# A change to a kernel

A Trainium2 kernel in raw Bass. Each change is traced through the code before it is run; then its result is given, and at the end why.

## The inputs

From the reference program:

~~~python
D_MODEL = 1024
BATCH = 1
SEQ = 512
DEPTH = 1
CHUNK = 64
N_HEADS_A = 4
HEAD_DIM_A = 64
WIDTH_A = N_HEADS_A * 2 * HEAD_DIM_A
Q_BLOCK = 128
N_HEADS_B = 8
HEAD_DIM_B = 64
WIDTH_B = N_HEADS_B * HEAD_DIM_B
N_PREV_CHUNKS = 8
REL_CLIP = 128
IN_COLS = 3 * WIDTH_A + 3 * WIDTH_B + 2 * D_MODEL
N_EXPERTS = 32
TOP_K = 4
D_FF = 1024
SWIGLU_ALPHA = 1.702
SWIGLU_LIMIT = 7.0
EXPERT_BLOCK = 128
DEEPNORM_ALPHA = (2 * DEPTH) ** 0.25
DEEPNORM_BETA = (8 * DEPTH) ** -0.25
LN_EPS = 1e-5
HEAD_DIM = D_MODEL // 16
NSA_HEADS = 6
NSA_KV_GROUPS = 2
NSA_HPG = NSA_HEADS // NSA_KV_GROUPS
CMP_BLOCK = 32
CMP_STRIDE = 16
CMP_HIDDEN = 2 * HEAD_DIM
SLC_BLOCK = 64
SLC_TOPN = 16
WINDOW = 512
NSA_QBLOCK = 64
FORCE_BONUS = 1000.0
NEG_BIG = -1e30
LB_FLOOR = 1e-30
SB_HEADS = 4
SB_QBLOCK = 128
HG_HEADS = 6
HG_KDIM = HEAD_DIM
HG_VDIM = HEAD_DIM
HG_CHUNK = 64
NUM_BUCKETS = 32
MAX_DISTANCE = 128
D_NSA = NSA_HEADS * HEAD_DIM
D_KV = NSA_KV_GROUPS * HEAD_DIM
D_SB = SB_HEADS * HEAD_DIM
def setup_inputs(seed=0):
    out = dict(first_inputs(seed))
    for name, value in second_inputs(seed + 1).items():
        if name != "x":
            out[name + "_2"] = value
    return out
def setup_inputs(seed=0):
    import zlib
    import numpy as np
    out = dict(_drawn_inputs(seed))
    spreads = {}
    factors = {'b_gate': 8.0,
     'lambda_q1': 24.477,
     'lambda_k1': 3.869,
     'lambda_q2': 4.906,
     'lambda_k2': 6.718,
     'subln_w': 5.452,
     'rel_bias': 8.0,
     'w_branch_b': 3.459,
     'b_router': 8.0,
     'b_exp_in': 8.0,
     'b_exp_out': 8.0,
     'cmp_pos_2': 8.0,
     'w_ck1_2': 5.547,
     'w_ck2_2': 5.529,
     'hg_norm_w_2': 5.943,
     'rel_bias_2': 5.089,
     'ln_b_2': 2.667}
    for name, (base, spread) in spreads.items():
        noise = np.random.default_rng([zlib.crc32(name.encode()), seed]).standard_normal(out[name].shape)
        drawn = base * np.exp(spread * noise) if base else spread * noise
        out[name] = jnp.asarray(drawn.astype(out[name].dtype))
    for name, factor in factors.items():
        out[name] = (out[name] * factor).astype(out[name].dtype)
    return out
~~~

## The kernel

This version passes the check below. Parts that the changes do not touch are left out, as marked.

~~~python
import math
import concourse.bass as bass
from concourse import mybir
from contextlib import ExitStack
F32 = mybir.dt.float32
BF16 = mybir.dt.bfloat16
F32R = mybir.dt.float32r
I32 = mybir.dt.int32
U32 = mybir.dt.uint32
ALU = mybir.AluOpType
ACT = mybir.ActivationFunctionType
AX = mybir.AxisListType
ds = bass.ds
P = 128
D = 1024
S = 512
NT = S // P
NK = D // P
NEG = -1e30
BEYOND = 3e38
LN_EPS = 1e-5
# ... lines 22 to 24 left out
HD = 64
WA = 512
NE, TOPK, FF = 32, 4, 1024
# ... lines 28 to 33 left out
C_ID, C_GT, C_LT, C_ONE, C_IOTA, C_DIST, C_P, C_END = 0, 128, 256, 384, 512, 640, 1152, 1160
# ... lines 35 to 46 left out
NEAR = 1 << NEAR_LEVELS
# ... lines 48 to 61 left out
    def sb(self, name, shape, dt=F32):
        return self.stack.enter_context(self.nc.sbuf_tensor(f"{self.name}_{name}", shape, dt))
    def overlaid(self, name, shape):
        return overlaid(self.nc, self.stack, f"{self.name}_{name}", shape)
    def sem(self, name):
        if self.spent is None:
            return self.stack.enter_context(self.nc.semaphore(f"{self.name}_{name}"))
        self.spent.append(self.nc.alloc_semaphore(f"{self.name}_{name}"))
        return self.spent[-1]
    def block(self):
        return self.stack.enter_context(self.nc.Block())
# ... lines 73 to 75 left out
        self.done = {n: 0 for n in names}
    def __getitem__(self, name):
        return self.sems[name]
    def counted(self, **counts):
        for name, count in counts.items():
            self.done[name] += count
def statistics(nc, k, i, halves=(0, 1)):
    for c in halves:
        nc.vector.bn_stats(k.stats[:, i, 6 * c:6 * c + 6], k.x[:, i, 512 * c:512 * c + 512])
class Split:
    def __init__(self, hi, lo, whole=None):
        self.hi, self.lo, self.whole = hi, lo, whole
# ... lines 88 to 90 left out
    nc.tensor.matmul(out, lhs.hi, rhs.hi, start=start, stop=False)
    nc.tensor.matmul(out, lhs.hi, rhs.lo, start=False, stop=False)
    return nc.tensor.matmul(out, lhs.lo, rhs.hi, start=False, stop=stop)
# ... lines 94 to 98 left out
NORM_SEMS = ("gain_in", "shift_in", "var_ready", "std_ready", "normed", "transposed", "copied", "hi_copied", "saved")
# ... lines 100 to 107 left out
        self.nc, self.k, self.x, self.mv = nc, k, x, st.sb("mv", [P, NT, 2])
        self.ve, self.std, self.r, self.t = (st.sb(a, [P, NT]) for a in ("ve", "std", "r", "t"))
    def variance(self, dve, a, b):
        for i in range(a, b):
            self.nc.vector.bn_aggr(self.mv[:, i, :], self.k.stats[:, i, :])
        dve.drain()
        return self.nc.vector.tensor_scalar(self.ve[:, a:b], self.mv[:, a:b, 1], LN_EPS, None, ALU.add)
# ... lines 115 to 117 left out
        nc, ve, r, t = self.nc, self.ve[:, a:b], self.r[:, a:b], self.t[:, a:b]
# ... lines 119 to 134 left out
    def scaled(self, i, part=slice(0, D)):
# ... lines 136 to 148 left out
        gain_in, shift_in, var_ready, std_ready, normed, transposed, copied, hi_copied = (k.norm[x] for x in NORM_SEMS[0:8])
        if save is not None:
            saved, saves = k.norm["saved"], k.norm.done["saved"]
        block = st.block()
        @block.sync
        def _(sp):
            if ahead is not None:
                load_ahead(sp, k, ahead)
            if save is not None:
                for i in range(NT):
                    sp.wait_ge(normed, n * NT + i + 1)
                    sp.dma_start(save[i * P:(i + 1) * P, :], x[:, i, :]).then_inc(saved, 16)
                sp.wait_ge(saved, saves + 16 * NT)
            if following:
                sp.wait_ge(normed, (n + 1) * NT)
                load_norm(sp, k, *following)
        @block.vector
        def _(dve):
            if done < NT:
                rows.variance(dve, done, NT).then_inc(var_ready, 1)
                dve.wait_ge(std_ready, stds + 1)
                rows.inverse(dve, done, NT)
            if done == 0:
                dve.wait_ge(gain_in, 16 * n + 16)
                dve.wait_ge(shift_in, 16 * n + 16)
            for i in range(done, NT):
                rows.row(dve, i).then_inc(normed, 1)
            if x_t is not None:
                for c in range(NK):
                    dve.wait_ge(hi_copied, n * NK + c + 1)
                    split_lower(nc.vector, k.bank[c % 4][:, :], x_t.hi[:, c, :], x_t.lo[:, c, :]).then_inc(copied, 1)
        @block.scalar
        def _(act):
            if done < NT:
                act.wait_ge(var_ready, stds + 1)
                rows.deviation(done, NT).then_inc(std_ready, 1)
            if x_t is not None:
                for c in range(NK):
                    act.wait_ge(transposed, n * NK + c + 1)
                    nc.scalar.copy(x_t.hi[:, c, :], k.bank[c % 4][:, :]).then_inc(hi_copied, 1)
        if x_t is not None:
            @block.tensor
            def _(pe):
                for c in range(NK):
                    if c >= 4:
                        pe.wait_ge(copied, n * NK + c - 3)
                    for i in range(NT):
                        if c == 0:
                            pe.wait_ge(normed, n * NT + i + 1)
                        last = nc.tensor.transpose(k.bank[c % 4][:, i * P:(i + 1) * P],
                                                   x[:, i, c * P:(c + 1) * P], k.ident)
                    last.then_inc(transposed, 1)
    k.norm.counted(normed=NT, std_ready=1, saved=16 * NT if save is not None else 0)
# ... lines 202 to 205 left out
COLUMN_SEMS = ("rows_landed", "cols_ps", "cols_ready", "scaled", "taken", "hi", "lo", "late_hi", "late_lo")
# ... lines 207 to 216 left out
        rows_in, cols, full = st.sb("norm_rows", [2 * NK, P]), st.sb("norm_cols", [P, 2 * NK]), st.sb("full", [P, 3, S])
        offset = st.sb("offset", [P, NT])
# ... lines 219 to 222 left out
        rows_landed, cols_ps, cols_ready, scaled, taken, v_hi, v_lo, unit_hi, unit_lo = (
            k.columns[a] for a in COLUMN_SEMS)
        v_ps, next_hi = st.sem("v_ps"), st.sem("next_hi")
        norm = RowNorm(nc, k, st, k.x)
        gain_in, shift_in, var_ready, std_ready, normed, transposed, copied, hi_copied = (
            k.norm[n] for n in NORM_SEMS[0:8])
        block = st.block()
# ... lines 230 to 399 left out
    k.norm.counted(normed=NT, std_ready=1)
    k.columns.counted(rows_landed=32, cols_ps=1, cols_ready=1, scaled=NT + 1, taken=NK, hi=4, lo=4, late_hi=2, late_lo=2)
# ... lines 402 to 409 left out
NORM_LAG, TURN_LAG, VALUE_LAG, RING = 1, 2, 3, 4
TURNED, WEIGHED, PROJECTED, FIRST_PROJECTED = (4, 5), 6, 7, (7, 2)
class Pairs:
    def __init__(self, units, items, mixed=False):
        self.units, self.items, self.per_unit, self.mixed = units, items, len(items), mixed
# ... lines 415 to 429 left out
    b.update((name, k.attention[name]) for name in ATTENTION_SEMS)
# ... lines 431 to 484 left out
                    last = nc.tensor.matmul(to[:, it["cols"]], pt[:, 0, j * P:(j + 1) * P], it["v"](u, 0, j),
                                            start=j == 0, stop=j == len(blocks) - 1)
# ... lines 487 to 489 left out
                        last = nc.tensor.matmul(to[HD * m:HD * m + HD, it["cols"]], it["v"](u, m, j),
                                                pt[0:rows, m, cols], start=it["first"] and j == 0,
                                                stop=it["last"] and j == it["weighs"][-1][0])
# ... lines 493 to 512 left out
                nc.vector.tensor_tensor(e, pair_scores(k, t, keys), it["bias"](u), ALU.add)
# ... lines 514 to 540 left out
                    nc.vector.tensor_tensor(l[:, 1:2], l[:, 1:2], it["scale"](u, 1), ALU.mult)
# ... lines 542 to 604 left out
        block = st.block()
        @block.vector
        def _(dve):
            dve.wait_ge(k.band_table_in, 16)
            nc.vector.memset(table[0:HD, :, S - HD:S], NEG)
def wait_carrier(engine, carrier):
    engine.tensor_tensor(carrier[:, 0:1], carrier[:, 1:2], carrier[:, 1:2], ALU.add)
UNIT_SEMS = ("w0_in", "w1_in", "w_hi", "w_split", "projected", "evacuated", "v_hi", "v_lo", "v_ps", "v_sb")
# ... lines 613 to 624 left out
        done = 0 if first is None else 1
# ... lines 626 to 637 left out
        w0_in, w1_in, w_hi, w_split, projected, evacuated, v_hi, v_lo, v_ps, v_sb = (k.units[x] for x in UNIT_SEMS)
# ... lines 639 to 650 left out
        block = st.block()
# ... lines 652 to 654 left out
        def _(sp):
            for u in range(split, units):
                if beside is not None and u == 2:
                    following(sp)
                if u == 1 and len(v_rows):
                    sp.wait_ge(v_ps, vp0 + len(v_rows))
                if u >= 2:
                    sp.wait_ge(projected, projected0 + (u - 1) * projections)
                for dma in load(sp, u, raw[u % 2]):
                    dma.then_inc(w_in[u % 2], 16)
            if following is not None and beside is None:
                sp.wait_ge(projected, projected0 + units * projections)
                following(sp)
        @block.gpsimd
        def _(pool):
            for u in range(split, units):
                for n in range(projections):
                    pool.wait_ge(w_hi, split0 + u * projections + n + 1)
                    split_lower(nc.gpsimd, raw[u % 2][:, n, :, :], upper[u % 2][:, n, :, :],
                                lower[u % 2][:, n, :, :]).then_inc(w_split, 1)
# ... lines 675 to 787 left out
    k.attention.counted(scored=items.n, out_copied=2 * units)
    k.units.counted(w0_in=loads * ((units + 1) // 2 - done), w1_in=loads * (units // 2 - (split - done)),
                    w_split=(units - split) * projections, projected=(units - done) * projections, evacuated=2 * units,
                    v_hi=NT if early else 0, v_ps=len(v_rows), v_sb=len(v_rows))
def attention_item(i, keys, q, kt, bias, v, scale, first=True, last=True):
# ... lines 793 to 797 left out
def first_attention_stage(nc, name, k, w, first_q, first_k, bias, scale, copy_out, upper_out=None, mixed=False,
                          following=None, projected_values=False, first=None, opened=False, prepare=None):
# ... lines 800 to 816 left out
        heads_stage(nc, name, k, load, 2, Pairs(4, items, mixed), v, q, copy_out, upper_out, keys=kt,
                    following=following, projected_values=projected_values, first=first, opened=opened, prepare=prepare)
HEADS_SEMS = ("ready", "transposed", "sum_ready", "std_ready", "weight_in", "weight_ready", "tile_out")
# ... lines 820 to 825 left out
        ready, transposed, sum_ready, std_ready, weight_in, weight_ready, tile_out = (
            k.heads[x] for x in HEADS_SEMS)
# ... lines 828 to 840 left out
        block = st.block()
        @block.sync
        def _(sp):
            if heads:
                with nc.allow_non_contiguous_dma(reason="a column of weights"):
                    sp.dma_start(wcol[:, :], weight).then_inc(weight_in, 16)
            if ahead is not None:
                ahead(sp)
# ... lines 849 to 936 left out
    k.heads.counted(transposed=tiles, ready=1 if heads else 0)
# ... lines 938 to 954 left out
        w_hi, w_lo, first_lo = st.sem("w_hi"), st.sem("w_lo"), st.sem("first_lo")
        FIRST = (slice(0, NK), slice(NK, 16), BRANCHES)
        full, zeros = st.sb("expert_biases", [96, 2 * FF]), st.sb("zeros", [P, D])
        bias_in, zero_ready, mixed_zeroed = (st.sem(x) for x in ("bias_in", "zero_ready", "mixed_zeroed"))
        block = st.block()
# ... lines 960 to 979 left out
        def _(pool):
            def split(p, f):
                for n, part in enumerate((GATES, BRANCHES)):
                    pool.wait_ge(w_hi, f * 2 + n + 2)
                    split_lower(nc.gpsimd, raw[p][:, part, :], upper[p][:, part, :], w[p].lo[:, part, :])\
                        .then_inc(w_lo, 1)
            split(1, 1)
            with pool.Fori(1, NK // 2) as q:
                for p in range(2):
                    split(p, q * 2 + p)
# ... lines 990 to 1088 left out
OUTPUT_SEMS = ("w0_in", "w1_in", "w0_hi", "m_hi", "m_lo", "w_hi", "w_lo", "product", "added")
# ... lines 1090 to 1102 left out
    o, norm, stds = k.output.done["w0_in"], k.norm.done["normed"] // NT, k.norm.done["std_ready"]
    with Stage(nc, name) as st:
        rows = RowNorm(nc, k, st, x)
        gain_in, shift_in, var_ready, std_ready, normed = (k.norm[n] for n in NORM_SEMS[0:5])
# ... lines 1107 to 1113 left out
        _, w1_in, _, m_hi, m_lo, w_hi, w_lo, product, added = (k.output[n] for n in OUTPUT_SEMS)
        block = st.block()
        @block.sync
        def _(sp):
            sp.dma_start(raw1[:, :, :], column_tiles(w_dram, 512, 512)).then_inc(w1_in, 16)
            if also is not None:
                also(sp)
            if save is not None:
                for i in range(READY):
                    sp.wait_ge(normed, norm * NT + i + 1)
                    sp.dma_start(save[i * P:(i + 1) * P, :], x[:, i, :]).then_inc(saved, 16)
                for c, part in enumerate(LAST_PARTS):
                    sp.wait_ge(normed, norm * NT + READY + c + 1)
                    sp.dma_start(save[READY * P:S, part], x[:, READY, part]).then_inc(saved, 16)
                sp.wait_ge(saved, saves + 16 * NT + 16)
        @block.scalar
        def _(act):
            for t in range(split, NK):
                if z is not None:
                    nc.scalar.activation(sg[:, t - split, :], gate_bank(k, t), ACT.Sigmoid).then_inc(z.sg, 1)
            for t in range(split, NK):
                if z is not None:
                    act.wait_ge(z.gated, t + 1)
                nc.scalar.copy(m.hi[:, t, :], m_t[:, t, :]).then_inc(m_hi, 1)
            act.wait_ge(w1_in, 16 * o + 16)
            for t in range(NK):
                nc.scalar.copy(w[1].hi[:, t, :], raw1[:, t, :]).then_inc(w_hi, 1)
            for i in range(groups):
                act.wait_ge(var_ready, stds + i + 1)
                rows.deviation(i, i + 1).then_inc(std_ready, 1)
# ... lines 1144 to 1200 left out
    k.output.counted(w0_in=1)
    k.norm.counted(std_ready=READY)
PIECES, INNER = 12, 8
LOADED, SPLIT = 8, 4
SUM_BANKS = (0, 1, 2, 3), (6, 7, 4, 5)
# ... lines 1206 to 1209 left out
def route_stage(nc, k, A, r):
    n0, t0, v0 = k.norm.done["normed"] // NT, k.norm.done["std_ready"], k.norm.done["saved"]
    with Stage(nc, "route", k.spent) as st:
# ... lines 1213 to 1216 left out
        pick, full = st.sb("pick", [P, NT, TOPK, NE]), st.sb("full", [96, D])
# ... lines 1218 to 1231 left out
        before = st.sb("before", [P, MAX_BLOCKS, NE], BF16)
        rest, places, isnone = (st.sb(n, [P, MAX_BLOCKS]) for n in ("rest", "places", "isnone"))
        total, weighted = st.sb("total", [P, 2], I32), st.sb("weighted", [P, NT, TOPK, NE])
# ... lines 1235 to 1237 left out
        gain_in, shift_in, var_ready, std_ready, normed, transposed, copied, hi_copied, saved = (
# ... lines 1239 to 1245 left out
        block = st.block()
# ... lines 1247 to 1269 left out
        def _(pool):
            nc.gpsimd.iota(token_no[:, :], pattern=[[P, NT], [0, TOPK]], base=1,
                           channel_multiplier=1).then_inc(token_no_ready, 1)
            pool.wait_ge(weights_ready, 1)
            nc.gpsimd.tensor_tensor(weighted[:, :, :, :], pick[:, :, :, :],
                                    r.weight[:, :, :].unsqueeze(3).to_broadcast([P, NT, TOPK, NE]), ALU.mult)
            pool.drain()
            for c in range(1, TOPK):
                nc.gpsimd.tensor_tensor(weighted[:, :, 0, :], weighted[:, :, 0, :], weighted[:, :, c, :], ALU.add)
                pool.drain()
            nc.gpsimd.tensor_copy(r.share[:, :, :, :], weighted[:, :, 0:1, :].to_broadcast([P, NT, 3, NE]))
# ... lines 1281 to 1327 left out
        def _(act):
# ... lines 1329 to 1343 left out
            for i in range(NT):
                last = nc.scalar.activation(r.weight[:, i, :], top[:, i, 0:TOPK], ACT.Exp, bias=nmax[:, i:i + 1],
                                            accum_out=wsum[:, i:i + 1])
# ... lines 1347 to 1471 left out
    k.norm.counted(normed=NT, std_ready=1, saved=16 * NT)
    k.split.counted(lo_ready=1, hi_ready=1)
def experts_stage(nc, k, A, r):
    with Stage(nc, "moe", k.spent) as st:
        ring, lower, piece_in = r.ring, r.lower, r.piece_in
# ... lines 1477 to 1481 left out
        second_hi, second_lo = (k.x_parts.lo[:, 4 + 2 * n:6 + 2 * n, :].rearrange("p a (b t) -> p (a b) t", t=P)
# ... lines 1483 to 1486 left out
        y, row_f, onehot = r.y, st.sb("row_f", [P, 1]), k.x_parts.hi[:, 2, :]
        r.mixed_in = [st.sem(f"mixed{i}_in") for i in range(NT)]
        used, hi_ready, lo_ready = st.sem("used"), st.sem("hi_ready"), st.sem("lo_ready")
        x_ps, x_hi_ready, x_lo_ready, sel_ready = (st.sem(n) for n in ("x_ps", "x_hi_ready", "x_lo_ready", "sel_ready"))
        g_ready, u_ready, sg_ready, a_ready = (st.sem(n) for n in ("g_ready", "u_ready", "sg_ready", "a_ready"))
# ... lines 1492 to 1499 stand in the diff
        w2 = A["w_in_2"][0]
        def close_lower(engine, h):
            part = slice(2 * h, 2 * h + 2)
            split_lower(engine, k.ahead[:, part, :], r.up[:, part, :], k.ahead_lower[:, part, :])
        def at(q, p, scale, offset=0):
            return scale * p + offset if q is None else q * (2 * scale) + (scale * (2 + p) + offset)
# ... lines 1506 to 1513 left out
        def each_pair(eng, iteration, last, before=None):
# ... lines 1515 to 1530 left out
        def _(sp):
            def expert(j):
                return sp.value_load(r.expert_i[0:1, ds(j, 1)], min_val=0, max_val=NE - 1)
            def load(e, s, n, h):
                sp.wait_ge(used, n + 1)
                sp.dma_start(ring[s][:, :, :], weight_piece(A, e, h)).then_inc(piece_in[s], 16)
# ... lines 1537 to 1545 left out
            def last(rest):
# ... lines 1547 to 1554 left out
                        .then_inc(r.close_in[h], 16)
                    sp.dma_start(k.ahead[:, part, 3 * P:4 * P], column_tiles(w2, KW2)[:, part, :]).then_inc(r.close_in[h], 16)
# ... lines 1557 to 1562 stand in the diff
            def gather(p, j):
                nc.gpsimd.tensor_copy(tok[:, p:p + 1], r.token[:, ds(j, 1)])
# ... lines 1565 to 1568 left out
            def scatter(j, evacuated, done):
                pool.wait_ge(y_sb, evacuated)
                nc.gpsimd.tensor_copy(dst[:, :], r.row[:, ds(j, 1)])
# ... lines 1572 to 1576 left out
                pool.sem_inc(y_free, 1)
# ... lines 1578 to 1582 left out
            def before():
                for p in range(2):
                    nc.gpsimd.indirect_dma_start(
                        out=rows_in[p][:, :], out_offset=None, in_=k.h1[:, :],
# ... lines 1587 to 1594 stand in the diff
        def _(pe):
            def transpose_rows(p, loads):
# ... lines 1597 to 1603 left out
            def add_bias(p, bank):
                for c in range(2):
                    cols = 512 * (bank + c)
                    nc.tensor.matmul(k.bank[bank + c][:, :], sel[p][:, :], r.bias[:, cols:cols + 512],
                                     start=True, stop=False)
            def products(n, s, h, bank, hi, lo, biased=True, halves=(0, 1), counted=True):
                u, pair = h % SPLIT, h % 4
                pe.wait_ge(lo_ready, n + 1)
                for t in range(2):
                    f = 2 * pair + t
                    for c in halves:
                        to, cols = k.bank[bank + c][:, :], slice(512 * c, 512 * c + 512)
# ... lines 1616 to 1621 left out
            def transpose_half(half, ready):
                pe.wait_ge(a_ready, ready)
# ... lines 1624 to 1654 left out
            def last_products(rest, n, halves, counted=False):
                return products(rest * PIECES + (LAST + n), slot(0, 0, n), INNER + n, 4, a_hi, a_lo, biased=False,
                                halves=halves, counted=counted)
# ... lines 1658 to 1660 left out
            def row_product(i, c):
                to, hot, half = k.bank[SUM_BANKS[c][i]][:, :], onehot[:, i * P:(i + 1) * P], slice(512 * c, 512 * c + 512)
                nc.tensor.matmul(to, hot, r.y_lower[:, half], start=False, stop=False)
                return nc.tensor.matmul(to, hot, y_rest[:, half], start=False, stop=True)
            def last(rest):
# ... lines 1666 to 1683 left out
                pe.wait_ge(sums_ready, 3)
                for i in range(NT):
                    row_product(i, 0).then_inc(summed, 1)
                pe.wait_ge(sums_ready, 4)
# ... lines 1688 to 1694 stand in the diff
                    last_share = nc.tensor.transpose(k.bank[4][0:96, i * P:(i + 1) * P],
                                                     r.share[:, i, :, :].rearrange("p g e -> p (g e)"), k.ident)
# ... lines 1697 to 1701 left out
        def _(act):
            def tokens_hi(ready, hi=x_hi):
                for half in range(2):
                    act.wait_ge(x_ps, ready + half)
                    nc.scalar.copy(hi[:, 4 * half:4 * half + 4, :], k.bank[6 + half][:, :]).then_inc(x_hi_ready, 1)
            def output(done, free, j):
                act.wait_ge(used, done)
                act.wait_ge(y_free, free)
                for c in range(2):
                    nc.scalar.activation(y[:, 512 * c:512 * c + 512], k.bank[4 + c][:, :], ACT.Copy,
                                         scale=r.slot_weight[:, ds(j, 1)]).then_inc(y_sb, 1)
            def activations_hi(half, ready):
                act.wait_ge(a_ps, ready)
                nc.scalar.copy(a_hi[:, 4 * half:4 * half + 4, :], k.bank[6 + half][:, :]).then_inc(a_hi_ready, 1)
            def upper_part(s, h, loads, free):
# ... lines 1717 to 1719 left out
                nc.scalar.copy(upper[h % SPLIT][:, :, :], ring[s][:, :, :]).then_inc(hi_ready, 1)
            def gate_sigmoids(done, free):
# ... lines 1722 to 1724 left out
                for half in range(2):
                    nc.scalar.activation(sg2[half][:, :], k.bank[half][:, :], ACT.Sigmoid, scale=SWI).then_inc(sg_ready, 1)
# ... lines 1727 to 1747 left out
            def last(rest):
# ... lines 1749 to 1754 left out
                for h in range(4):
                    if h % 2 == 0:
# ... lines 1757 to 1767 stand in the diff
            def tokens_lo(ready, hi=x_hi, lo=x_lo):
                for half in range(2):
                    part = slice(4 * half, 4 * half + 4)
                    dve.wait_ge(x_hi_ready, ready + half)
                    nc.vector.tensor_tensor(lo[:, part, :].rearrange("p t n -> p (t n)"), k.bank[6 + half][:, :],
                                            hi[:, part, :].bitcast(F32).rearrange("p t n -> p (t n)"),
                                            ALU.subtract).then_inc(x_lo_ready, 1)
            def before():
                dve.drain().then_inc(y_free, 1)
            def select(j, p):
                nc.vector.tensor_scalar(sel[p][:, :], k.const[0:96, C_P + 1:C_P + 2].to_broadcast([96, P]),
                                        r.expert[0:96, ds(j, 1)], None, ALU.is_equal).then_inc(sel_ready, 1)
            def gated(half, ready):
                dve.wait_ge(sg_ready, ready)
# ... lines 1782 to 1790 left out
            def activations_lo(half, ready):
                part = slice(4 * half, 4 * half + 4)
                dve.wait_ge(a_hi_ready, ready)
                nc.vector.tensor_tensor(a_lo[:, part, :].rearrange("p t n -> p (t n)"), k.bank[6 + half][:, :],
                                        a_hi[:, part, :].bitcast(F32).rearrange("p t n -> p (t n)"),
                                        ALU.subtract).then_inc(a_lo_ready, 1)
# ... lines 1797 to 1800 left out
            def iteration(q, p):
# ... lines 1802 to 1828 left out
                if first:
# ... lines 1830 to 1832 left out
                    split_lower(nc.vector, k.bank[4][LOWER_SHARE, :], share_t[LOWER_SHARE, :], share_t[LOWER_SHARE, :])\
                        .then_inc(sums_ready, 1)
            def last(rest):
# ... lines 1836 to 1839 left out
                for half in range(2):
                    activations_lo(half, rest * 2 + 3 + half)
# ... lines 1842 to 1848 stand in the diff
                                                   row_f[:, 0:1], float(-P * i), ALU.subtract, ALU.is_equal)
                done.then_inc(sums_ready, 1)
                def output_rest(c):
                    half = slice(512 * c, 512 * c + 512)
                    dve.wait_ge(y_sb, rest * 2 + (3 + c))
# ... lines 1854 to 1872 stand in the diff
    m, t0 = k.norm.done["normed"] // NT, k.norm.done["std_ready"]
    h0, l0, c0, p0, q0 = (k.split.done[a] for a in ("hi_ready", "lo_ready", "copied", "projected", "w_in"))
    d0, e0 = k.heads.done["ready"], k.heads.done["transposed"]
    u0, u1 = k.units.done["w0_in"] + 96, k.units.done["w1_in"] + 32
    with Stage(nc, "combine", k.spent) as st:
# ... lines 1878 to 1881 left out
        full, offset = st.sb("full", [P, 3, S]), st.sb("offset", [P, NT])
        rows_in, cols = st.sb("norm_rows", [2 * NK, P]), st.sb("norm_cols", [P, 2 * NK])
        nat_in, nat_lo = st.sem("nat_in"), st.sem("nat_lo")
        rows_landed, cols_ps, cols_ready, scaled, taken, _, _, nat_hi, _ = (k.columns[a] for a in COLUMN_SEMS)
        rows0, ps0, ready0, scaled0, taken0, _, _, nat0, _ = (k.columns.done[a] for a in COLUMN_SEMS)
        w1 = [st.sb(f"w1{a}", [P, 16, P]) for a in range(2)]
        src = [r.ring[2][:, a, :].rearrange("p (g t) -> p g t", g=2) for a in range(2)]
        blk = [r.ring[3][:, a, 0:32 * N_CMP].rearrange("p (l g n) -> p l g n", l=16, g=2) for a in range(2)]
# ... lines 1890 to 1895 left out
        hid_ps, arg_ready, tanh_ready, hid_ready, cmp_ps, blocks = (
            k.heads[a] for a in ("ready", "sum_ready", "std_ready", "weight_ready", "transposed", "tile_out"))
# ... lines 1898 to 1906 stand in the diff
            sp.dma_start(nat[:, :, P:NW], column_tiles(w2, VW2, Z2 - VW2)).then_inc(nat_in, 16)
# ... lines 1908 to 1913 left out
            with nc.allow_non_contiguous_dma(reason="positions by feature"):
# ... lines 1915 to 1929 stand in the diff
                for i in range(NT):
                    last = nc.tensor.transpose(k.bank[CLOSE_TURNED[c % 4]][:, i * P:(i + 1) * P],
# ... lines 1932 to 1945 stand in the diff
                if f in (1, 3):
# ... lines 1947 to 1950 left out
            for i in range(NT):
                for f in range(NK):
                    last = split_product(nc, k.bank[4 + i][:, 0:NW], k.x_parts[:, f, i * P:(i + 1) * P], w_nat[:, f, :],
# ... lines 1954 to 1964 left out
            for f in range(NK):
                split_product(nc, k.bank[FIRST_BANK][:, :], q_w[:, f, :], k.x_parts[:, f, :], f == 0, f == NK - 1)
            pe.wait_ge(hid_ready, d0 + 1)
            for g in range(2):
                nc.tensor.matmul(k.bank[0][HD * g:HD * g + HD, 0:N_CMP], wc2[0][:, :],
                                 act_h[:, g * N_CMP:(g + 1) * N_CMP], start=True, stop=True)
                last = nc.tensor.matmul(k.bank[1][0:N_CMP, HD * g:HD * g + HD],
# ... lines 1972 to 1987 stand in the diff
            act.wait_ge(nat_in, 32)
# ... lines 1989 to 2004 left out
            for i in range(NT):
# ... lines 2006 to 2027 stand in the diff
                    dve.wait_ge(transposed, m * NK + t + 1)
                    if t >= 3:
                        dve.wait_ge(copied, m * NK + t - 2)
                    nc.vector.tensor_scalar(full[:, t % 3, :], k.bank[CLOSE_TURNED[t % 4]][:, :], cols[:, t:t + 1],
                                            cols[:, NK + t:NK + t + 1], ALU.mult, ALU.add).then_inc(taken, 1)
                c = t - 1
                if c >= 0:
                    dve.wait_ge(hi_copied, m * NK + c + 1)
                    split_lower(nc.vector, full[:, c % 3, :], k.x_parts.hi[:, c, :], k.x_parts.lo[:, c, :])\
# ... lines 2037 to 2041 left out
            def rescale(i):
                nc.vector.tensor_tensor(x[:, i, :], x[:, i, :], k.gain[:, :], ALU.mult)
                dve.drain()
                nc.vector.tensor_tensor(x[:, i, :], x[:, i, :], k.shift[:, :], ALU.add).then_inc(scaled, 1)
# ... lines 2046 to 2073 left out
            dve.drain()
            nc.vector.tensor_tensor(act_h[:, :], th[:, :], hid[:, :], ALU.mult).then_inc(hid_ready, 1)
# ... lines 2076 to 2081 stand in the diff
    k.heads.counted(ready=1, transposed=1)
def nsa_attention_stage(nc, k, A, n, out, following, beside):
# ... lines 2084 to 2129 left out
def stick_breaking_stage(nc, k, A, out_t, up_qk):
# ... lines 2131 to 2136 left out
    with Stage(nc, "sb") as st:
# ... lines 2138 to 2141 left out
        v, beyond = st.sb("v", [P, NT, 256]), st.sb("beyond", [P, P])
# ... lines 2143 to 2149 left out
        block = st.block()
# ... lines 2151 to 2159 left out
        def _(sp):
            sp.dma_start(raw_v[:, :, :], column_tiles(w2, SBV, 256)).then_inc(w_in, 16)
            sp.wait_ge(projected, p0 + 4)
            load_ahead(sp, k, column_tiles(w2, HGF, HG_W))
        @block.tensor
        def _(pe):
# ... lines 2166 to 2197 left out
            def weigh(s):
                pe.wait_ge(a_exp, s + 1)
                rows, cols = slice(HD * (s % 2), HD * (s % 2) + HD), slice(HD * s, HD * s + HD)
# ... lines 2201 to 2233 left out
        def _(act):
            def evacuate(m, bank):
                n = PROJECTIONS[m]
                act.wait_ge(projected, p0 + m + 1)
                nc.scalar.activation(qk[:, n, :], k.bank[bank][:, :], ACT.Copy,
                                     scale=HD ** -0.5 if n < 2 else 1.0).then_inc(qk_sb, 1)
# ... lines 2240 to 2316 left out
    k.split.counted(hi_ready=1, lo_ready=1, projected=6, w_in=16, copied=4)
# ... lines 2318 to 2320 left out
def hgrn_gates_stage(nc, k, A, h, z):
    w2, ahead_loads = A["w_in_2"][0], k.ahead_loads
    h0, l0, p0, w0, c0 = (k.split.done[x] for x in ("hi_ready", "lo_ready", "projected", "w_in", "copied"))
    with Stage(nc, "hgates") as st:
# ... lines 2325 to 2336 left out
        block = st.block()
        @block.sync
        def _(sp):
            sp.dma_start(raws[1], column_tiles(w2, HGQ, HG_W)).then_inc(q_in, 16)
            sp.wait_ge(projected, p0 + HG_UNITS)
            sp.dma_start(raws[2], column_tiles(w2, HGI, HG_W)).then_inc(v_in, 16)
            sp.wait_ge(projected, p0 + 2 * HG_UNITS + NT)
            sp.dma_start(k.ahead[:, :, 0:3 * P], column_tiles(w2, Z_FIRST[0], 3 * P)).then_inc(z.loaded[0], 16)
            sp.dma_start(k.ahead[:, :, 3 * P:4 * P], column_tiles(w2, Z_FIRST[3])).then_inc(z.loaded[1], 16)
# ... lines 2346 to 2370 left out
        def _(act):
            act.wait_ge(k.ahead_in, ahead_loads)
            for u in range(HG_UNITS):
                cols = slice(u * P, u * P + P)
# ... lines 2375 to 2446 left out
    k.split.counted(hi_ready=HG_UNITS + 2, lo_ready=HG_UNITS + 2, projected=2 * HG_UNITS + NT, w_in=16, copied=HG_UNITS)
# ... lines 2448 to 2496 left out
        def _(sp):
            for f in range(Z_BETWEEN, Z_EARLY):
                sp.wait_ge(z_ps, f - 3)
                sp.dma_start(z.raw[f], column_tiles(A["w_in_2"][0], Z_FIRST[f])).then_inc(z.loaded[f - 2], 16)
            sp.wait_ge(arg_ready, N)
            for f in range(Z_EARLY, NK):
                sp.dma_start(rest_tile(z.raw_rest, f), column_tiles(A["w_in_2"][0], Z_FIRST[f])).then_inc(z.loaded[4], 16)
        @block.gpsimd
        def _(pool):
            nc.gpsimd.memset(near[:, :], 0.0).then_inc(zeroed, 1)
            nc.gpsimd.memset(carried[:, :, :, :], 0.0)
            nc.gpsimd.memset(att[:, :, :], 0.0).then_inc(zeroed, 1)
# ... lines 2509 to 2747 left out
def hgrn_norm_stage(nc, k, A, z, o, m_t, m_lower):
# ... lines 2749 to 2751 left out
    with Stage(nc, "hgt") as st:
        sq, sums, std = st.sb("sq", [P, NT, HG_W]), st.sb("sums", [P, NT * HEADS]), st.sb("std", [P, NT * HEADS])
        wcol, sg = st.sb("wcol", [P, TILES]), st.sb("sg", [P, S])
        sum_ready, std_ready, weight_in, ready, transposed = (
# ... lines 2756 to 2759 left out
        def _(sp):
            with nc.allow_non_contiguous_dma(reason="a column of weights"):
                sp.dma_start(wcol[:, :], weight).then_inc(weight_in, 16)
            load_ahead(sp, k, column_tiles(A["w_out_2"][0], 0, 512))
# ... lines 2764 to 2779 left out
        def _(act):
            nc.scalar.copy(z.upper[1][:, :, :], rest_tile(z.raw_rest, Z_EARLY + 1)).then_inc(z.hi, 1)
            act.wait_ge(sum_ready, n + 1)
            nc.scalar.activation(std[:, :], sums[:, :], ACT.Sqrt).then_inc(std_ready, 1)
            nc.scalar.activation(sg[:, :], gate_bank(k, Z_BETWEEN), ACT.Sigmoid).then_inc(z.sg, 1)
            act.wait_ge(weight_in, 16 * n + 16)
            for c in range(TILES):
                act.wait_ge(transposed, t0 + c + 1)
                nc.scalar.activation(m_t[:, NK - TILES + c, :], k.bank[c][:, :], ACT.Copy, scale=wcol[:, c:c + 1])
            act.wait_ge(z.gated, Z_BETWEEN + 1)
            nc.scalar.copy(z.m_upper[:, Z_BETWEEN, :], m_t[:, Z_BETWEEN, :]).then_inc(z.m_hi, 1)
            output_upper(nc, act, k)
# ... lines 2792 to 2820 left out
class Kernel:
    pass
COMPRESSED = (("table", (6, BW)), ("ks_t", (S,)), ("kw_t", (S,)), ("vs", (NT, P)), ("vw", (NT, P)), ("vc", (P,)),
              ("kc_t", (N_CMP,)), ("gates", (NT, 18)), ("cmp_bias", (6, NT * N_CMP)))
BEYOND_SIZE = 12544 - 4096
def compressed_keys(space):
    n, at, parts = Kernel(), 0, []
    for _, shape in COMPRESSED:
        size = shape[0] * (shape[1] if len(shape) == 2 else 1)
        part = space[:, at:at + size]
        parts.append(part if len(shape) == 1 else part.rearrange("p (a b) -> p a b", a=shape[0]))
        at += size
    assert at <= BEYOND_SIZE
    n.table, n.ks_t, n.kw_t, n.vs, n.vw, n.vc, n.kc_t, n.gates, n.cmp_bias = parts
    return n
def program(nc, A, out):
    k = Kernel()
    k.spent = []
    with ExitStack() as stack:
        def sb(name, shape, dt=F32):
            return stack.enter_context(nc.sbuf_tensor(name, shape, dt))
# ... lines 2842 to 2864 left out
        k.mixed = nc.dram_tensor("mixed", (S + P, D), F32, kind="Internal").ap()
# ... lines 2866 to 2926 left out
        beyond, beyond_lower = overlaid(nc, keys, "beyond", [P, BEYOND_SIZE])
        with ExitStack() as moe:
# ... lines 2929 to 2938 left out
            (r.y, r.y_lower), r.onehot = overlaid(nc, moe, "y", [P, D]), rsb("onehot", [P, 512])
            rsb("spacing", [P, 112])
            r.ring, r.lower = ([
                x[:, 4 * s:4 * s + 4, :].rearrange("p (a b) t -> p a (b t)", a=2) for x in (first, second) for s in range(2)]
                + [third[:, 2 * FF * s:2 * FF * s + 2 * FF].rearrange("p (a b) -> p a b", a=2) for s in range(LOADED - 4)]
                for first, second, third in ((m_t, above, beyond), (m_lower, above_lower, beyond_lower)))
            r.mixed = lambda i: r.ring[2 + i // 2][:, i % 2, :]
            r.piece_in = [moe.enter_context(nc.semaphore(f"piece{s}_in")) for s in range(LOADED)]
# ... lines 2947 to 2955 stand in the diff
            def msb(name, shape, dt=F32):
                return mixer.enter_context(nc.sbuf_tensor(name, shape, dt))
# ... lines 2958 to 2970 left out
            z.hi, z.lo, z.ps, z.sg, z.gated, z.m_hi = (mixer.enter_context(nc.semaphore(f"z_{x}")) for x in (
# ... lines 2972 to 3030 left out
~~~

## The check

Each version is built for the chip and then run in the instruction-level simulator with its race detector on. The run must end, and the outputs must be finite and agree with the reference within bounds. A version can fail by a data race, a semaphore race, a deadlock, NaN or inf, wrong values, a read of memory that it has not written, or a refusal by the build. The simulator fills memory that was never written with NaN and refuses most reads of bytes that still belong to an earlier tile.

## Change 1, to the kernel above

~~~diff
--- before.py
+++ after.py
@@ -1492,8 +1492,9 @@
         a_ps, a_hi_ready, a_lo_ready = (st.sem(n) for n in ("a_ps", "a_hi_ready", "a_lo_ready"))
         y_sb, y_free, stored = st.sem("y_sb"), st.sem("y_free"), st.sem("stored")
         share_ps, sums_ready, y_half, summed = (st.sem(n) for n in ("share_ps", "sums_ready", "y_half", "summed"))
+        r.sums_ready, r.summed = sums_ready, summed
         r.close_in, w_hi = [st.sem(f"close{h}_in") for h in range(2)], k.columns["hi"]
-        hi0, last_weight, y_rest = k.columns.done["hi"], st.sb("last_weight", [P, 1]), k.x_parts.hi[:, 0:2, :].rearrange(
+        hi0, last_weight, y_rest = k.columns.done["hi"], st.sb("last_weight", [P, 2]), k.x_parts.hi[:, 0:2, :].rearrange(
             "p a b -> p (a b)")
         share_t, LOWER_SHARE = k.x_parts.lo[0:96, 0, :], slice(2 * NE, 3 * NE)
         block = st.block()
@@ -1557,6 +1558,7 @@
                 sp.wait_ge(y_free, rest + 2)
                 for i in range(NT):
                     sp.dma_start(r.mixed(i), k.mixed[i * P:(i + 1) * P, :]).then_inc(r.mixed_in[i], 16)
+                r.closing.sync(sp)
             each_pair(sp, iteration, last)
         @block.gpsimd
         def _(pool):
@@ -1587,8 +1589,11 @@
                         in_offset=bass.IndirectOffsetOnAxis(ap=r.token[:, p:p + 1], axis=0)).then_inc(rows_sem[p], 16)
                 pool.wait_ge(k.row_stored, 32 + 16 * NT)
             def last(rest):
-                pool.wait_ge(w_hi, hi0 + 4)
-                close_lower(nc.gpsimd, 3)
+                for h in (2, 3):
+                    pool.wait_ge(w_hi, hi0 + h + 1)
+                    close_lower(nc.gpsimd, h)
+                    pool.drain()
+                pool.sem_inc(r.closing.late_split, 1)
             each_pair(pool, iteration, last, before)
             pool.drain()
         @block.tensor
@@ -1688,7 +1693,8 @@
                 for i in range(NT):
                     if i >= 2:
                         share_product(i, 1)
-                    row_product(i, 1)
+                    row_product(i, 1).then_inc(summed, 1)
+                r.closing.tensor(pe)
             def first():
                 keep_busy(nc, k, 5, (512,) * 4)
                 for i in range(NT):
@@ -1757,11 +1763,13 @@
                         act.wait_ge(r.close_in[h // 2], 32)
                     part = slice(2 * h, 2 * h + 2)
                     nc.scalar.copy(r.up[:, part, :], k.ahead[:, part, :]).then_inc(w_hi, 1)
+                nc.scalar.activation(last_weight[:, 1:2], k.const[:, C_ONE:C_ONE + 1], ACT.Sqrt)
                 act.wait_ge(y_free, rest + 2)
                 for c in range(2):
                     act.wait_ge(y_half, c + 1)
                     nc.scalar.activation(r.y_lower[:, 512 * c:512 * c + 512], k.bank[4 + c][:, :], ACT.Copy,
                                          scale=r.slot_weight[:, ds(rest + 1, 1)]).then_inc(y_sb, 1)
+                r.closing.scalar(act)
             each_pair(act, iteration, last)
         @block.vector
         def _(dve):
@@ -1842,7 +1850,7 @@
                 for n in range(1, 4):
                     lower_part(rest * PIECES + LAST + n, slot(0, 0, n), n)
                 nc.vector.tensor_copy(row_f[:, :], r.row[:, ds(rest + 1, 1)])
-                nc.vector.tensor_copy(last_weight[:, :], r.slot_weight[:, ds(rest + 1, 1)])
+                nc.vector.tensor_copy(last_weight[:, 0:1], r.slot_weight[:, ds(rest + 1, 1)])
                 dve.drain()
                 for i in range(NT):
                     done = nc.vector.tensor_scalar(onehot[:, i * P:(i + 1) * P], k.const[:, C_IOTA:C_IOTA + P],
@@ -1854,19 +1862,14 @@
                     nc.vector.scalar_tensor_tensor(out=y_rest[:, half], in0=k.bank[4 + c][:, :], scalar=last_weight[:, 0:1],
                                                    in1=r.y_lower[:, half].bitcast(F32), op0=ALU.mult, op1=ALU.subtract)\
                         .then_inc(sums_ready, 1)
-                for h in range(3):
+                for h in range(2):
                     dve.wait_ge(w_hi, hi0 + h + 1)
                     close_lower(nc.vector, h)
-                    if h == 1:
-                        output_rest(0)
-                output_rest(1)
-                for i in range(NT):
-                    dve.wait_ge(r.mixed_in[i], 16)
-                    dve.wait_ge(summed, i + 1)
-                    nc.vector.tensor_tensor(k.x[:, i, 0:512], r.mixed(i)[:, 0:512], k.bank[SUM_BANKS[0][i]][:, :], ALU.add)
+                    output_rest(h)
+                r.closing.vector(dve)
             each_pair(dve, iteration, last, before)
 CLOSE_TURNED, CLOSE_COLS = (4, 5, 6, 7), 1
-def closing_stage(nc, k, A, r, n, x):
+def closing_programs(nc, k, A, r, n, x):
     w2 = A["w_in_2"][0]
     NW = P + (Z2 - VW2)
     NH = 4 * N_CMP
@@ -1898,9 +1901,14 @@
         norm = RowNorm(nc, k, st, x)
         gain_in, shift_in, var_ready, std_ready, normed, transposed, copied, hi_copied = (
             k.norm[a] for a in NORM_SEMS[0:8])
-        block = st.block()
-        @block.sync
-        def _(sp):
+        left_sum, row_sum, gap, minus_mean = (st.sb(a, [P, NT]) for a in ("left_sum", "row_sum", "gap", "minus_mean"))
+        squares = st.sb("squares", [P, 2, NT])
+        squared, squared0 = k.columns["lo"], k.columns.done["lo"]
+        left_normed, left0 = k.columns["late_lo"], k.columns.done["late_lo"]
+        late_split = st.sem("late_split")
+        halves = slice(0, 512), slice(512, D)
+        def sync(sp):
+            sp.wait_ge(r.sums_ready, 4)
             for a, v in enumerate((A["ln2_g"][0], A["ln2_b"][0])):
                 sp.dma_start(rows_in[NK * a:NK * a + NK, :], v.rearrange("(c p) -> c p", p=P)).then_inc(rows_landed, 16)
             sp.dma_start(nat[:, :, 0:P], column_tiles(w2, VS2)).then_inc(nat_in, 16)
@@ -1915,15 +1923,16 @@
                 for a in range(2):
                     sp.dma_start(pos[HD * a:HD * a + HD, :],
                                  A["cmp_pos_2"][0][16 * a:16 * a + 16, :].rearrange("l d -> d l")).then_inc(c1_in[0], 16)
+            sp.wait_ge(r.summed, 2 * NT)
             for g in range(2):
                 sp.dma_start(q_raw[:, :, HD * g:HD * g + HD], column_tiles(w2, Q2 + 192 * g, HD)).then_inc(q_in, 16)
+            sp.wait_ge(squared, squared0 + 2 * NT)
             sp.wait_ge(k.t5_stored, 16)
             skewed = bass.AP(k.z_t5_handle, P - 1, [[6 * 1024 - 1, P], [1024, 6], [1, BW]])
             sp.dma_start(n.table, skewed).then_inc(table_in, 16)
             sp.wait_ge(scaled, scaled0 + NT + 1)
             load_norm(sp, k, A["ln_g_2"][0], A["ln_b_2"][0])
-        @block.tensor
-        def _(pe):
+        def tensor(pe):
             def turn(c):
                 if c >= 4:
                     pe.wait_ge(taken, taken0 + c - 3)
@@ -1932,14 +1941,18 @@
                                                x[:, i, c * P:(c + 1) * P], k.ident)
                 last.then_inc(transposed, 1)
             pe.wait_ge(rows_landed, rows0 + 32)
+            pe.wait_ge(r.sums_ready, 4 + NT)
             nc.tensor.transpose(k.bank[CLOSE_COLS][:, 0:2 * NK], rows_in[:, :], k.ident[0:2 * NK, 0:2 * NK])\
                 .then_inc(cols_ps, 1)
             pe.wait_ge(var_ready, t0 + 1)
             keep_busy(nc, k, 3, (512, 512))
-            pe.wait_ge(normed, (m + 1) * NT)
+            pe.wait_ge(left_normed, left0 + NT)
             for c in range(4):
                 turn(c)
+            pe.wait_ge(normed, (m + 1) * NT)
             for f in range(NK):
+                if f == 4:
+                    pe.wait_ge(late_split, 1)
                 pe.wait_ge(copied, m * NK + f + 1)
                 for c in range(4):
                     last = split_product(nc, k.bank[c][:, :], w[c][:, f, :], k.x_parts[:, f, :], f == 0, f == NK - 1)
@@ -1972,16 +1985,24 @@
                                         act_h[:, (2 + g) * N_CMP:(3 + g) * N_CMP], wc2[1][:, :],
                                         start=True, stop=True)
             last.then_inc(cmp_ps, 1)
-        @block.scalar
-        def _(act):
-            act.wait_ge(cols_ps, ps0 + 1)
-            nc.scalar.copy(cols[:, :], k.bank[CLOSE_COLS][:, 0:2 * NK]).then_inc(cols_ready, 1)
+        def scalar(act):
+            def squares_of(h, i, ready):
+                act.wait_ge(r.sums_ready, ready)
+                nc.scalar.activation(r.ring[4 + h][:, i // 2, halves[i % 2]], x[:, i, halves[h]], ACT.Square, scale=-512.0,
+                                     bias=left_sum[:, i:i + 1], accum_out=squares[:, h, i:i + 1]).then_inc(squared, 1)
+            for h in range(2):
+                for i in range(NT):
+                    squares_of(h, i, 4 + NT * h + i + 1)
+                if h == 0:
+                    act.wait_ge(cols_ps, ps0 + 1)
+                    nc.scalar.copy(cols[:, :], k.bank[CLOSE_COLS][:, 0:2 * NK]).then_inc(cols_ready, 1)
             act.wait_ge(var_ready, t0 + 1)
             norm.deviation(0, NT).then_inc(std_ready, 1)
             act.wait_ge(scaled, scaled0 + 1)
-            for i in (1, 3):
-                nc.scalar.activation(x[:, i, :], x[:, i, :], ACT.Identity, scale=norm.r[:, i:i + 1],
-                                     bias=offset[:, i:i + 1]).then_inc(normed, 1)
+            for half, done in zip(halves, (left_normed, normed)):
+                for i in (1, 3):
+                    nc.scalar.activation(x[:, i, half], x[:, i, half], ACT.Identity, scale=norm.r[:, i:i + 1],
+                                         bias=offset[:, i:i + 1]).then_inc(done, 1)
             for c in range(NK):
                 act.wait_ge(taken, taken0 + c + 1)
                 nc.scalar.copy(k.x_parts.hi[:, c, :], full[:, c % 3, :]).then_inc(hi_copied, 1)
@@ -2006,22 +2027,37 @@
                 nc.scalar.activation(n.gates[:, i, :], k.bank[4 + i][:, 2 * P:NW], ACT.Sigmoid)
             act.wait_ge(arg_ready, d0 + 1)
             nc.scalar.activation(th[:, :], arg[:, :], ACT.Tanh, scale=0.7978845608028654).then_inc(tanh_ready, 1)
-        @block.vector
-        def _(dve):
+        def vector(dve):
+            def add_rows(h, i, start, total):
+                dve.wait_ge(r.summed, NT * h + i + 1)
+                nc.vector.tensor_tensor_reduce(x[:, i, halves[h]], r.mixed(i)[:, halves[h]], k.bank[SUM_BANKS[h][i]][:, :],
+                                               1.0, start, ALU.add, ALU.add, total[:, i:i + 1]).then_inc(r.sums_ready, 1)
             for i in range(NT):
-                nc.vector.tensor_tensor(x[:, i, 512:D], r.mixed(i)[:, 512:D], k.bank[SUM_BANKS[1][i]][:, :], ALU.add)
-                statistics(nc, k, i, (0,))
-                dve.drain()
-                statistics(nc, k, i, (1,))
-            dve.drain()
-            norm.variance(dve, 0, NT).then_inc(var_ready, 1)
+                dve.wait_ge(r.mixed_in[i], 16)
+                add_rows(0, i, 0.0, left_sum)
+            dve.drain()
+            for i in range(NT):
+                add_rows(1, i, left_sum[:, i:i + 1], row_sum)
+            dve.drain()
+            nc.vector.scalar_tensor_tensor(out=gap[:, :], in0=left_sum[:, :], scalar=-2.0, in1=row_sum[:, :],
+                                           op0=ALU.mult, op1=ALU.add)
+            nc.vector.tensor_scalar(minus_mean[:, :], row_sum[:, :], -1.0 / D, None, ALU.mult)
+            dve.drain()
+            nc.vector.tensor_tensor(gap[:, :], gap[:, :], gap[:, :], ALU.mult)
+            dve.drain()
+            nc.vector.tensor_scalar(gap[:, :], gap[:, :], 1.0 / D ** 2, -LN_EPS, ALU.mult, ALU.add)
+            dve.wait_ge(squared, squared0 + 2 * NT)
+            nc.vector.tensor_tensor(norm.ve[:, :], squares[:, 0, :], squares[:, 1, :], ALU.add)
+            dve.drain()
+            nc.vector.scalar_tensor_tensor(out=norm.ve[:, :], in0=norm.ve[:, :], scalar=1.0 / (512.0 ** 2 * D), in1=gap[:, :],
+                                           op0=ALU.mult, op1=ALU.subtract).then_inc(var_ready, 1)
             dve.wait_ge(std_ready, t0 + 1)
             norm.inverse(dve, 0, NT)
-            nc.vector.scalar_tensor_tensor(out=offset[:, :], in0=norm.mv[:, :, 0], scalar=-1.0, in1=norm.r[:, :],
-                                           op0=ALU.mult, op1=ALU.mult).then_inc(scaled, 1)
-            for i in (0, 2):
-                nc.vector.tensor_scalar(x[:, i, :], x[:, i, :], norm.mv[:, i, 0:1], norm.r[:, i:i + 1],
-                                        ALU.subtract, ALU.mult).then_inc(normed, 1)
+            nc.vector.tensor_tensor(offset[:, :], minus_mean[:, :], norm.r[:, :], ALU.mult).then_inc(scaled, 1)
+            for half, done in zip(halves, (left_normed, normed)):
+                for i in (0, 2):
+                    nc.vector.tensor_scalar(x[:, i, half], x[:, i, half], minus_mean[:, i:i + 1], norm.r[:, i:i + 1],
+                                            ALU.add, ALU.mult).then_inc(done, 1)
             dve.wait_ge(cols_ready, ready0 + 1)
             for t in range(NK + 1):
                 if t < NK:
@@ -2076,6 +2112,10 @@
             dve.wait_ge(cmp_ps, e0 + 1)
             nc.vector.tensor_copy(n.kc_t[:, :], k.bank[0][:, 0:N_CMP])
             nc.vector.tensor_copy(n.vc[0:N_CMP, :], k.bank[1][0:N_CMP, 0:P])
+    r.closing = Kernel()
+    r.closing.sync, r.closing.tensor, r.closing.scalar, r.closing.vector = sync, tensor, scalar, vector
+    r.closing.late_split = late_split
+    k.columns.counted(lo=2 * NT, late_lo=NT)
     k.norm.counted(normed=NT, std_ready=1)
     k.split.counted(hi_ready=1, lo_ready=1, copied=4, projected=NT + 1, w_in=32)
     k.units.counted(w0_in=96, w1_in=32)
@@ -2947,9 +2987,9 @@
             r.rows_in = [k.ahead[:, 2 * p:2 * p + 2, :].rearrange("p a b -> p (a b)") for p in range(2)]
             r.rows_sem = [moe.enter_context(nc.semaphore(f"rows{p}_in")) for p in range(2)]
             route_stage(nc, k, A, r)
+            n = compressed_keys(beyond)
+            closing_programs(nc, k, A, r, n, k.x)
             experts_stage(nc, k, A, r)
-            n = compressed_keys(beyond)
-            closing_stage(nc, k, A, r, n, k.x)
         free_semaphores(nc, k.spent)
         w2 = A["w_in_2"][0]
         with mixer:
~~~

### Trace

1. The hunks in order.
- 1492: `r.sums_ready, r.summed` are published; `last_weight` grows from [P,1] to [P,2].
- 1557: SP calls `r.closing.sync(sp)` at the end of `last`.
- 1587: Pool runs `close_lower` for h = 2, 3, drains, then increments `late_split`.
- 1688: the second-half `row_product(i, 1)` increments `summed`; PE runs `closing.tensor`.
- 1757: ACT writes `last_weight[:, 1:2]` with a Sqrt, then runs `closing.scalar`.
- 1842 and 1854: DVE uses column 0, runs `close_lower` for h = 0, 1 interleaved with `output_rest`, and loses the first-half add.
- 1898 to 2027: the combine block becomes four functions. Row sums come from `tensor_tensor_reduce`, squares from ACT on semaphore `columns["lo"]`, half-normed counts on `columns["late_lo"]`.
- 2076 and 2947: the functions are stored, counts added, and `closing_programs` is called before `experts_stage`.

2. Values of `sums_ready`. The printed increments are the `split_lower` of the lower share, `done.then_inc(sums_ready, 1)`, then two from `output_rest`, making 4. All come from DVE, and PE already waits 3 and 4. The `add_rows` calls then give 5 to 8 for the left half and 9 to 12 for the right. ACT waits `4 + NT*h + i + 1`: 5 for (0,0), 8 for (0,3), 9 for (1,0), 12 for (1,3). Each matches the add that wrote that x half.

3. Values of `summed`. `row_product(i, 0)` gives 1 to 4, `row_product(i, 1)` gives 5 to 8. `add_rows` waits `NT*h + i + 1`, the same numbers. SP waits 8. All increments are PE's, and matmuls complete in program order.

4. Does anything wait in a ring? DVE add (0,0) needs `mixed_in[0]` and `summed` 1; PE gets there with `sums_ready` 3. PE's second half needs 4, which `output_rest(1)` gives before any `add_rows`. ACT after four squares waits `cols_ps`; PE's transpose there needs `rows_landed` and `sums_ready` 8, neither depending on ACT's later work. SP's rows need only `sums_ready` 4. DVE then waits `squared` 8, which ACT reaches after copying cols. No cycle appears. `output_rest(h)` follows the wait on `w_hi` hi0+h+1, and ACT makes all four of those copies before its y halves.

5. PSUM. `SUM_BANKS` is (0,1,2,3) and (6,7,4,5). The column transpose writes bank 1 after `pe.wait_ge(r.sums_ready, 4 + NT)`, so add (0,1) has read it. `keep_busy` on bank 3 and `turn` on banks 4 to 7 follow `var_ready`, after every add. The products write bank 1 after `copied`, which needs `taken`, which needs `cols_ready`. These accesses are ordered. The add reads one PSUM tensor and one SBUF tensor, within the limit of one PSUM input that the Trainium skill's "PSUM — Partial Sum Buffer" sets.

6. Does the variance still come out? ACT forms (left_sum − 512x)², that is 512²(x − left mean)². Summed over 1024 columns and divided by 512²·1024 it is the variance plus (mean − left mean)². `gap` is row_sum − 2·left_sum, which is 1024·(mean − left mean); its square over 1024² is the term to subtract. `-LN_EPS` inside `gap` is subtracted too, so `ve` is variance + eps. `row_sum` starts from `left_sum[:, i:i+1]`, hence is the whole sum if the scalar is the initial value, as the left call's 0.0 suggests. `minus_mean` with ALU.add and the offset product agree in sign.

7. Read-after-write on DVE. `left_sum` is drained before the right half reads it; `row_sum` and `left_sum` before `gap`; `gap` and `minus_mean` before the square; the scaled `gap` and `ve` before the last operation. "VectorE: DVE Perf Modes" demands something between such pairs, and `dve.drain()` or a semaphore is there each time. `norm.r` feeds the offset directly after `norm.inverse`, whose body is left out; the old code consumed it at the same place.

8. Is x overwritten while a square reads it? DVE normalises after `std_ready`, which ACT gives after all eight squares. ACT normalises its own rows after its wait on `scaled`, which DVE gives behind its wait for `squared` 8. PE reads columns 0 to 511 in `turn(0..3)` after `left_normed` reaches left0+4, two increments from ACT and two from DVE, the full count. The right half is guarded by `normed`, moved in front of the f loop. The later `turn` calls are in left-out lines after that wait.

9. Weight lower parts. f = 0..3 need h = 0, 1 on DVE, finished before `sums_ready` 8. f = 4..7 need h = 2, 3 on Pool: `late_split` comes after a drain for each, and PE waits it at `f == 4`.

10. Scratch. The squares land in `r.ring[4 + h]`, the first 4096 columns of `beyond`, where `n.table` also starts. `sp.wait_ge(squared, squared0 + 2 * NT)` precedes the table load. Earlier readers of those slots are the expert splits and, through `r.lower`, the expert products, which precede the row products that `summed` counts.

11. The removed block took a barrier with it, and `with Stage(nc, "combine", k.spent)` now closes before the moe stage allocates. So combine tensors may share addresses with moe tensors. Is a moe tensor live when combine writes? SP's first write follows `sums_ready` 4, after `output_rest(1)` has read `last_weight`. ACT's y copies follow `y_free` rest+2 from Pool, so scatters are past, and `y_half` puts the expert products of each half behind its copy. What PE still reads then is `r.y_lower`, `y_rest` and `onehot` in `x_parts`, `share_t` and likely `r.out_bias`, none of them stage tensors by the printed lines. `x_parts` is rewritten only after `transposed`, behind those matmuls.

12. `q_raw` waits `summed` 8, consistent with lying over something the row products read. Its placement is left out, as is that of `nat`. Pool may still read `k.ahead` then; no printed line places a closing load there.

13. Build order. `r.mixed_in`, `r.sums_ready` and `r.summed` are read inside functions called from the moe blocks, after assignment. `r.closing` exists before `experts_stage`. The place that sets `r.up` is left out. Counts advanced early are for norm, columns, split, units and heads; the printed moe lines read only `columns.done["hi"]`, which the new counting leaves alone.

14. ACT's Sqrt on a column of ones writes column 1 while DVE writes column 0: disjoint bytes, and column 1 is never read. Square takes a bias pointer and an accumulator, as printed activations do.

15. Weighing: no printed line yields a fault. The riskiest new access is SP loading combine tensors over the moe stage without a barrier; `sp.wait_ge(r.sums_ready, 4)` closes it, with the later waits on `summed` and `squared`. The remaining doubt is a race in unprinted placements, then the operand form of `tensor_tensor_reduce`. A pass is forecast.

Verdict before the run: it passes the check (chance of passing: 70 in 100).

### Result

The version passed the check. It also gave the right result on a Trainium2 chip.

## Why change 1 passed

A near version failed with a data race:

~~~text
RaceCondition: Single-core race (core 0)
WRITE(combine_full) without proper synchronization with prior op WRITE(combine_full) which is Activation instruction #915, but this WRITE is only synchronized with Activation instructions through #914.
Prior Instruction I-5773 : ACT Activation wait:S[moe_sums_ready]>=5 out=[dt.float32@combine_full_set:[[1536, 128], [1, 512]], dt.float32@combine_squares_set:[[8, 128], [1, 1]]] in=[dt.float32@xs_set:[[4096, 128], [1, 512]], dt.float32@combine_left_sum_set:[[4, 128], [1, 1]], -512, 0] func=ActivationFunctionType.Square  update:S[columns_lo]++1
[cut]
~~~

From that version to this one:

~~~diff
--- before.py
+++ after.py
@@ -1927,4 +1927,5 @@
             for g in range(2):
                 sp.dma_start(q_raw[:, :, HD * g:HD * g + HD], column_tiles(w2, Q2 + 192 * g, HD)).then_inc(q_in, 16)
+            sp.wait_ge(squared, squared0 + 2 * NT)
             sp.wait_ge(k.t5_stored, 16)
             skewed = bass.AP(k.z_t5_handle, P - 1, [[6 * 1024 - 1, P], [1024, 6], [1, BW]])
@@ -1988,5 +1989,5 @@
             def squares_of(h, i, ready):
                 act.wait_ge(r.sums_ready, ready)
-                nc.scalar.activation(full[:, h, :], x[:, i, halves[h]], ACT.Square, scale=-512.0,
+                nc.scalar.activation(r.ring[4 + h][:, i // 2, halves[i % 2]], x[:, i, halves[h]], ACT.Square, scale=-512.0,
                                      bias=left_sum[:, i:i + 1], accum_out=squares[:, h, i:i + 1]).then_inc(squared, 1)
             for h in range(2):
~~~

The easiest break was the discarded full-size output of the eight Square activations. The near version wrote it to `full[:, h, :]`, so four activations per `h` shared 512 columns. ACT had only `act.wait_ge(r.sums_ready, ready)` between them, a wait on DVE.

The message names the earlier write: the activation waiting for `moe_sums_ready` >= 5, that is `squares_of(0, 0, 5)`. The other writer is cut. It is likely the next square, (0, 1): DVE writes `full` only after `dve.wait_ge(squared, squared0 + 2 * NT)`, behind all eight. On that reading the message gives the rule: the checker does not count queue order as ordering two ACT writes to the same bytes.

Here `r.ring[4 + h][:, i // 2, halves[i % 2]]` gives each square its own 512 columns: four quarters of a [P, 2, 1024] slot, two slots, eight disjoint targets. The `squares` entries are distinct too.

The slots are the first 4096 columns of `beyond`, where `n.table` begins. The added `sp.wait_ge(squared, squared0 + 2 * NT)` stands before the table DMA and keeps it behind the squares. No run shown here has the ring scratch without that wait.

The trace in hindsight. The forecast was right. The counts recompute: `sums_ready` 4 then 5 to 12, `summed` 1 to 8, `left_normed` four, and the variance algebra of step 6.

Step 10 came nearest to the real cause: it placed the scratch in the first 4096 columns of `beyond` and cited the wait before the table load. It never asked whether two squares share a target, which is what the near version got wrong, and step 15 ranked another access as riskiest.

Steps 8, 11 and 12 leaned on left-out lines: the later `turn` calls, which tensors share addresses, and where `q_raw` and `nat` lie. The pass settles these for the simulator, along with the operand form of `tensor_tensor_reduce`; the correct result on the chip was reported separately.

To carry over. When a change adds activations kept only for their `accum_out`, check that their unused full-size outputs go to disjoint bytes or are separated by a wait that covers the earlier one or an explicit drain, and that the next owner of the scratch waits for the last of them.
